# A change to a kernel

A Trainium2 kernel in Tile. Each change is traced through the code before it is run; then its result is given, and at the end why.

## The inputs

From the reference program:

~~~python
D_MODEL = 2048
BATCH = 1
SEQ = 256
DEPTH = 1
MLA_HEADS = 8
Q_LORA = 512
KV_LORA = 512
QK_NOPE = 128
QK_ROPE = 64
V_DIM = 128
ROPE_THETA = 10000.0
Q_BLOCK = 128
DIL_HEADS = 8
DIL_DIM = 128
DIL_PATTERNS = ((128, 1), (512, 4), (2048, 16))
DIL_BLOCK = 64
N_BRANCH = 2
D_FF = -(-8 * D_MODEL // (3 * 256)) * 256
RMS_EPS = 1e-6
NEG_INF = -1e30
D_IN = Q_LORA + KV_LORA + QK_ROPE + 3 * DIL_HEADS * DIL_DIM + N_BRANCH * D_MODEL
kernel_name = "hybrid_mla_dilated_gated_encoder"
_drawn_inputs = setup_inputs
def setup_inputs(seed: int = 0) -> dict:
    key = jax.random.key(seed)
    ks = jax.random.split(key, 22)
    def dense(k, fan_in, fan_out):
        return jax.random.normal(k, (DEPTH, fan_in, fan_out), jnp.float32) * fan_in ** -0.5
    def gain(k, n):
        return 1.0 + 0.05 * jax.random.normal(k, (DEPTH, n), jnp.float32)
    return {
        "x": jax.random.normal(ks[0], (BATCH, SEQ, D_MODEL), jnp.float32),
        "g_mix": gain(ks[1], D_MODEL),
        "w_in": dense(ks[2], D_MODEL, D_IN),
        "b_gate": 0.02 * jax.random.normal(ks[3], (DEPTH, N_BRANCH * D_MODEL), jnp.float32),
        "g_cq": gain(ks[4], Q_LORA),
        "w_uq": dense(ks[5], Q_LORA, MLA_HEADS * (QK_NOPE + QK_ROPE)),
        "g_ckv": gain(ks[6], KV_LORA),
        "w_ukv": dense(ks[7], KV_LORA, MLA_HEADS * (QK_NOPE + V_DIM)),
        "g_q_nope": gain(ks[8], QK_NOPE),
        "g_q_rope": gain(ks[9], QK_ROPE),
        "g_k_nope": gain(ks[10], QK_NOPE),
        "g_k_rope": gain(ks[11], QK_ROPE),
        "g_q_dil": gain(ks[12], DIL_DIM),
        "g_k_dil": gain(ks[13], DIL_DIM),
        "w_o_mla": dense(ks[14], MLA_HEADS * V_DIM, D_MODEL),
        "w_o_dil": dense(ks[15], DIL_HEADS * DIL_DIM, D_MODEL),
        "w_o": dense(ks[16], D_MODEL, D_MODEL),
        "g_ffn": gain(ks[17], D_MODEL),
        "w_gate_up": dense(ks[18], D_MODEL, 2 * D_FF),
        "w_down": dense(ks[19], D_FF, D_MODEL),
    }
def setup_inputs(seed=0):
    import zlib
    import numpy as np
    out = dict(_drawn_inputs(seed))
    spreads = {}
    factors = {'g_mix': 3.71,
     'b_gate': 8.0,
     'g_cq': 8.0,
     'g_ckv': 8.0,
     'g_q_nope': 8.0,
     'g_q_rope': 8.0,
     'g_k_nope': 8.0,
     'g_k_rope': 8.0,
     'g_q_dil': 8.0,
     'g_k_dil': 8.0,
     'g_ffn': 7.393}
    for name, (base, spread) in spreads.items():
        noise = np.random.default_rng([zlib.crc32(name.encode()), seed]).standard_normal(out[name].shape)
        drawn = base * np.exp(spread * noise) if base else spread * noise
        out[name] = __import__('jax').numpy.asarray(drawn.astype(out[name].dtype))
    for name, factor in factors.items():
        out[name] = (out[name] * factor).astype(out[name].dtype)
    return out
~~~

## The kernel

This version passes the check below. Parts that the changes do not touch are left out, as marked.

~~~python
import math
from collections import deque
from contextlib import ExitStack
import numpy as np
import concourse.bass as bass
import concourse.tile as tile
from concourse import mybir
from concourse._compat import with_exitstack
from concourse.masks import make_identity
F32 = mybir.dt.float32
F32R = mybir.dt.float32r
AF = mybir.ActivationFunctionType
ALU = mybir.AluOpType
AX = mybir.AxisListType
PSUM = bass.MemoryType.PSUM
P = 128
S = 256
NT = S // P
DM = 2048
KD = DM // P
QL = 512
KVL = 512
H = 8
NOPE = 128
ROPE = 64
DFF = 5632
EPS = 1e-6
NEG = -1e30
PATTERNS = ((128, 1), (512, 4), (2048, 16))
MLA_SCALE = (NOPE + ROPE) ** -0.5
DIL_SCALE = 128 ** -0.5
OFF_B = QL + KVL
OFF_GATE = OFF_B + ROPE + 3 * H * 128
CK = 2
AHEAD = 3
class Job:
    def __init__(self, gen, after=()):
        self.gen, self.after, self.ready, self.done = gen, tuple(after), 0, False
    def runnable(self, step):
        return not self.done and self.ready <= step and all(a.done for a in self.after)
    def advance(self, step):
        try:
            gap = next(self.gen)
            self.ready = step + gap
        except StopIteration:
            self.done = True
    def finish(self, step):
        for a in self.after:
            a.finish(step)
        while not self.done:
            self.advance(step)
class Group:
    def __init__(self, w, c0, n, ks, lhs, evac, needs=None, sizes=None):
# ... lines 54 to 75 stand in the diff
        return pss.tile([P, 1024], F32, name=name, tag="side")
    def f32(ap):
        return ap.bitcast(F32)
    xd = a["x"][0].rearrange("(t p) d -> p t d", p=P)
    od = out[0].rearrange("(t p) d -> p t d", p=P)
# ... lines 81 to 112 stand in the diff
        n = math.prod(ss.shape[1:])
        v = small(list(ss.shape), name + "_v")
        r = small(list(ss.shape), name)
        nc.gpsimd.tensor_scalar(v, ss, 1.0 / d, EPS, op0=ALU.mult, op1=ALU.add)
        flat = (lambda z: z) if len(ss.shape) == 2 else (lambda z: z.rearrange("p a b -> p (a b)"))
        nc.gpsimd.tensor_tensor(flat(r), flat(v), mhalf[:, :n], op=ALU.pow)
        return r
    def split_evac(hi, lo, ps, scale=None):
        if scale is None:
            nc.scalar.copy(hi, ps)
            nc.vector.tensor_sub(lo, ps, f32(hi))
        else:
            nc.scalar.activation(hi, ps, AF.Copy, scale=scale)
            nc.vector.scalar_tensor_tensor(lo, ps, scale, f32(hi), op0=ALU.mult, op1=ALU.subtract)
    class Act:
        def __init__(self, name, nk):
            self.name, self.nk = name, nk
            self.h, self.l = {}, {}
        def tiles(self, q):
            if q not in self.h:
                self.h[q] = t4([P, 4, S], f"{self.name}h{q}", F32R)
                self.l[q] = t4([P, 4, S], f"{self.name}l{q}", F32R)
            return self.h[q], self.l[q]
        def __call__(self, k):
            return self.h[k // 4][:, k % 4, :], self.l[k // 4][:, k % 4, :]
    def transpose_in(act, k0, nk, src, gname=None):
        ps = side(f"tr_{act.name}{k0}").rearrange("p (k s) -> p k s", s=S)
        for k in range(nk):
            for t in range(NT):
                nc.tensor.transpose(ps[:, k, t * P:(t + 1) * P], src(t, k0 + k), ident)
        h, l = act.tiles(k0 // 4)
        o = k0 % 4
        if gname is None:
            for i in range(0, nk, 2):
                j = min(i + 2, nk)
                split_evac(h[:, o + i:o + j], l[:, o + i:o + j], ps[:, i:j])
        else:
            for k in range(nk):
# ... lines 151 to 170 stand in the diff
    limited = deque()
    lat, cT, latjob = {}, {"cq": Act("cqT", 4), "ckv": Act("ckvT", 4)}, {}
    def evac_lat(which):
        def evac(ps, step):
            xstat.finish(step)
            c = t4([P, NT, 512], which)
            ss = small([P, NT], "ss" + which)
            sq = t4([P, NT, 512], "sq" + which)
# ... lines 179 to 191 stand in the diff
    segs = (("kr", 0, ROPE), ("qd", ROPE, 1024), ("kd", ROPE + 1024, 1024), ("vd", ROPE + 2048, 1024))
# ... lines 193 to 201 stand in the diff
    bdone = {}
    def evac_b(j):
        lo, hi = 448 * j, 448 * (j + 1)
        def evac(ps, step):
            for n, o, w in segs:
                b, e = max(lo, o), min(hi, o + w)
# ... lines 208 to 253 stand in the diff
    gr = small([P, 2, ROPE], "gr")
    rt = small([P, 4, NT, ROPE], "rt")
    tab = {}
    def load_late():
        nc.sync.dma_start(cosd, a["cosd"].rearrange("(t p) d -> p t d", p=P))
        nc.sync.dma_start(sind, a["sind"].rearrange("(t p) d -> p t d", p=P))
        for i, n in enumerate(("g_q_rope", "g_k_rope")):
            src = a[n][0]
# ... lines 262 to 308 stand in the diff
        ss = small([P, NT], "ss_kr")
        sq = small([P, NT, ROPE], "sq_kr")
        for t in range(NT):
# ... lines 312 to 322 stand in the diff
        yield 2
        ps = side("krps").rearrange("p (v s) -> p v s", s=S)
        for v in range(2):
            for t in range(NT):
                nc.tensor.transpose(ps[:, v, t * P:(t + 1) * P], km[:, t, v], ident)
# ... lines 328 to 335 stand in the diff
        nc.tensor.matmul(ps, ah, bl, start=False, stop=False)
# ... lines 337 to 399 stand in the diff
                for t in range(NT):
                    nc.tensor.transpose(ps[:, e, c, t * P:(t + 1) * P], pr[:, 2 * e + t, c * P:(c + 1) * P], ident)
        th, tl = t4([P, 2, 2, S], nm + "th", F32R), t4([P, 2, 2, S], nm + "tl", F32R)
        for e in range(2):
            split_evac(th[:, e], tl[:, e], ps[:, e])
        yield 2
# ... lines 406 to 429 stand in the diff
        b = sp.tile([P, 512], F32, name=f"bias{c}", tag="bias", bufs=2)
        src = a["b_gate"][0]
        nc.sync.dma_start(b, bass.AP(tensor=src.tensor, offset=src.offset + c * 512, ap=[[0, P], [1, 512]]))
        gbias[c] = b
    def gate_evac(ps, c, name):
        z = t4([P, NT, 512], name)
        for t in range(NT):
            nc.vector.scalar_tensor_tensor(z[:, t], ps[:, t], st["x"][:, t:t + 1], gbias[c], op0=ALU.mult, op1=ALU.add)
        return z
    def evac_g0(j):
        def evac(ps, step):
            g0[j] = gate_evac(ps, j, f"g0_{j}")
        return evac
    def evac_ya(j):
        def evac(ps, step):
            nc.scalar.activation(g0[j], g0[j], AF.Sigmoid)
            nc.vector.tensor_mul(g0[j], ps, g0[j])
        return evac
    def evac_g1(j):
        def evac(ps, step):
            tj[j] = gate_evac(ps, 4 + j, f"g1_{j}")
            nc.scalar.activation(tj[j], tj[j], AF.Sigmoid)
        return evac
    def evac_yb(j):
        def evac(ps, step):
            nc.vector.tensor_mul(tj[j], ps, tj[j])
            nc.vector.tensor_add(tj[j], tj[j], g0[j])
            def job():
                transpose_in(mT, 4 * j, 4, lambda t, k: tj[j][:, t, (k % 4) * P:(k % 4 + 1) * P])
                return
                yield
            mjobs[j] = Job(job())
            mjobs[j].ready = step + 2
            jobs.append(mjobs[j])
        return evac
    x1, hT, hjobs, xres = {}, Act("hT", KD), {}, {}
    ss2 = small([P, NT, 4], "ss2")
    def load_xres(j):
        xres[j] = t4([P, NT, 512], f"xres{j}")
        nc.sync.dma_start(xres[j], xd[:, :, j * 512:(j + 1) * 512])
    def evac_wo(j):
        def evac(ps, step):
            x1[j] = t4([P, NT, 512], f"x1_{j}")
            nc.vector.tensor_add(x1[j], ps, xres[j])
            sq = t4([P, NT, 512], f"sq1_{j}")
            for t in range(NT):
                nc.scalar.activation(sq[:, t], x1[j][:, t], AF.Square, accum_out=ss2[:, t, j:j + 1])
            def job():
                transpose_in(hT, 4 * j, 4, lambda t, k: x1[j][:, t, (k % 4) * P:(k % 4 + 1) * P], "g_ffn")
                return
                yield
            hjobs[j] = Job(job())
            hjobs[j].ready = step + 2
            jobs.append(hjobs[j])
            if j == 3:
                s = small([P, NT], "ss2s")
                nc.vector.tensor_reduce(s, ss2, axis=AX.X, op=ALU.add)
                st["2"] = rstd_of(s, DM, "r2")
        return evac
    sg, hidT, djobs = {}, {}, {}
    def evac_gate(half, i):
        def evac(ps, step):
            z = t4([P, NT, 512], f"sg{half}_{i}")
            for t in range(NT):
                nc.scalar.activation(z[:, t], ps[:, t], AF.Silu, scale=st["2"][:, t:t + 1])
            sg[half, i] = z
        return evac
    def evac_up(half, i):
        def evac(ps, step):
            z = sg[half, i]
            for t in range(NT):
                nc.vector.scalar_tensor_tensor(z[:, t], ps[:, t], st["2"][:, t:t + 1], z[:, t], op0=ALU.mult, op1=ALU.mult)
            def job():
                transpose_in(hidT[half], 4 * i, 4, lambda t, k: z[:, t, (k % 4) * P:(k % 4 + 1) * P])
                return
                yield
            djobs[half, i] = Job(job())
            djobs[half, i].ready = step + 2
            jobs.append(djobs[half, i])
        return evac
    def evac_down(half, j):
        def evac(ps, step):
            nc.vector.tensor_add(x1[j], ps, x1[j])
            if half == 1:
                nc.sync.dma_start(od[:, :, j * 512:(j + 1) * 512], x1[j])
        return evac
    groups = []
    need_x = {k: (lambda k=k: [xjobs[k // 2]]) for k in range(KD)}
    def g_in(c0, n, evac, needs=None, sizes=None):
        groups.append(Group(W["w_in"], c0, n, range(KD), xT, evac, needs or need_x, sizes))
    def g_b(j):
        g_in(OFF_B + 448 * j, 448, evac_b(j))
    g_in(0, 512, evac_lat("cq"), sizes=[1, 1, 2, 2, 2, 2, 2, 2, 2])
    g_in(512, 512, evac_lat("ckv"))
# ... lines 524 to 541 stand in the diff
    halves = (range(0, 6), range(6, 11))
    for half, js in enumerate(halves):
        hidT[half] = Act(f"hid{half}", 4 * len(js))
        for i, j in enumerate(js):
            nh = {k: (lambda k=k: [hjobs[k // 4]]) for k in range(KD)}
            groups.append(Group(W["w_gate_up"], 512 * j, 512, range(KD), hT, evac_gate(half, i), nh))
            groups.append(Group(W["w_gate_up"], DFF + 512 * j, 512, range(KD), hT, evac_up(half, i), nh))
        for j in range(4):
            wd = W["w_down"][js[0] * 512:(js[-1] + 1) * 512]
            groups.append(Group(wd, 512 * j, 512, range(4 * len(js)), hidT[half], evac_down(half, j),
                                {k: (lambda k=k, half=half: [djobs[half, k // 4]]) for k in range(4 * len(js))}))
    chunks = []
    for gi, g in enumerate(groups):
        ks, sizes = list(g.ks), list(g.sizes or [])
        while ks:
            n = sizes.pop(0) if sizes else CK
            chunks.append((g, gi, ks[:n], ks[0] == g.ks[0], len(ks) <= n))
            ks = ks[n:]
    wt, parts, gps = {}, {}, {}
    first_chunk = {}
# ... lines 562 to 570 stand in the diff
        src = g.w[ks[0] * P:(ks[-1] + 1) * P, g.c0:g.c0 + g.n]
        nc.sync.dma_start(t, src.rearrange("(k p) n -> p k n", p=P))
        wt[i] = t
    def split(i):
        g, gi, ks, _, _ = chunks[i]
        t = wt.pop(i)
        h = wp.tile([P, len(ks), g.n], F32R, name=f"wh{i}", tag="wh")
        l = wp.tile([P, len(ks), g.n], F32R, name=f"wl{i}", tag="wl")
        nc.scalar.copy(h, t)
        nc.vector.tensor_sub(l, t, f32(h))
        parts[i] = (h, l)
    def needs_of(i):
        g, gi, ks, _, _ = chunks[i]
        return [j for k in ks if k in g.needs for j in g.needs[k]()]
    def products(i):
        g, gi, ks, first, last = chunks[i]
        if first:
            gps[gi] = psm.tile([P, NT, 512], F32, name=f"g{gi}", tag="main")
        ps = gps[gi]
        h, l = parts.pop(i)
        for n, k in enumerate(ks):
            ah, al = g.lhs(k)
            for t in range(NT):
                s = slice(t * P, (t + 1) * P)
                mm3(ps[:, t, :g.n], ah[:, s], al[:, s], h[:, n], l[:, n], first and n == 0, last and n == len(ks) - 1)
        return ps
    names = [g.evac.__qualname__ for g in groups]
    def gidx(fn_name, nth=0):
        return [i for i, n in enumerate(names) if f".{fn_name}." in n][nth]
    def at(gi, fn, ahead=8):
        early.setdefault(max(0, first_chunk[gi] - ahead), []).append(fn)
    at(gidx("evac_b"), load_late)
    def load_tab():
        tab["t"] = t4([P, 2, NT, S], "tab").rearrange("p c t s -> p c (t s)")
        nc.sync.dma_start(tab["t"].rearrange("p c (t s) -> p c t s", t=NT),
                          a["tab"].rearrange("c (t p) s -> p c t s", p=P))
    at(gidx("evac_b", 5), load_tab)
    for j in range(4):
        at(gidx("evac_g0", j), lambda j=j: load_bias(j))
        at(gidx("evac_g1", j), lambda j=j: load_bias(4 + j))
# ... lines 611 to 631 stand in the diff
            fn()
        if i + AHEAD + 1 < n:
            load(i + AHEAD + 1)
        if i + 1 < n and chunks[i][1] == 0:
            for j in needs_of(i + 1):
                j.finish(i)
        for j in needs_of(i):
            j.finish(i)
        if i + AHEAD < n:
            split(i + AHEAD)
        ps = products(i)
        g, gi, _, _, last = chunks[i]
        if last:
            g.evac(ps, i)
            if gi in after_evac:
                after_evac[gi]()
            for nme in ("qd", "kd"):
                if bdone[nme].done and prep[nme] not in jobs and not prep[nme].done and nme not in st:
                    st[nme] = True
                    jobs.append(prep[nme])
        ran = 0
        while jobs and jobs[0].done:
            jobs.popleft()
        for j in list(jobs):
            if ran < 1 and j.runnable(i):
                j.advance(i)
                ran += 1
        while limited and limited[0].done:
            limited.popleft()
        for j in list(limited)[:2]:
            if ran < 1 and j.runnable(i):
                j.advance(i)
                ran += 1
    assert not any(not j.done for j in jobs) and not limited
_INS = ["x", "g_mix", "w_in", "b_gate", "g_cq", "w_uq", "g_ckv", "w_ukv", "g_q_nope", "g_q_rope", "g_k_nope",
        "g_k_rope", "g_q_dil", "g_k_dil", "w_o_mla", "w_o_dil", "w_o", "g_ffn", "w_gate_up", "w_down"]
def _tables():
    f = np.float32
    inv = np.power(f(10000.0), -np.arange(0, ROPE, 2, dtype=f) / f(ROPE)).astype(f)
    ang = np.arange(S, dtype=f)[:, None] * inv[None, :]
    cos, sin = np.cos(ang).astype(f), np.sin(ang).astype(f)
    d = np.abs(np.arange(S)[:, None] - np.arange(S)[None, :])
    count = np.zeros((S, S), np.int64)
    for window, dil in PATTERNS:
        count += (d % dil == 0) & (d // dil <= window // (2 * dil))
    logc = np.where(count > 0, np.log(np.maximum(count, 1).astype(np.float64)), NEG).astype(f)
    return {
        "cosd": np.concatenate([cos, cos], 1),
        "sind": np.concatenate([sin, sin], 1),
        "tab": np.stack([d.astype(f), logc]),
    }
def kernel(**inputs):
    import concourse.bacc as _bacc
# ... lines 685 to 688 left out
    for name, arr in given.items():
        arrays[f"in_{name}_dram"] = arr
        args[name] = nc.dram_tensor(f"in_{name}_dram", arr.shape, mybir.dt.from_np(arr.dtype), kind="ExternalInput").ap()
    out = nc.dram_tensor("out_0_dram", (1, S, DM), F32, kind="ExternalOutput").ap()
# ... lines 693 to 696 left out
~~~

## The check

Each version is built for the chip and then run in the instruction-level simulator with its race detector on. The run must end, and the outputs must be finite and agree with the reference within bounds. A version can fail by a data race, a semaphore race, a deadlock, NaN or inf, wrong values, a read of memory that it has not written, or a refusal by the build. The simulator fills memory that was never written with NaN and refuses most reads of bytes that still belong to an earlier tile. Tile gives a tile its slot at its first write; tiles of one tag take their slots in the order in which the code first writes them, while other ready work may be reordered; a deadlock over slots is found when the kernel is built.

## Change 1, to the kernel above

~~~diff
--- before.py
+++ after.py
@@ -54,22 +54,25 @@
         self.w, self.c0, self.n, self.ks = w, c0, n, ks
         self.lhs, self.evac, self.needs = lhs, evac, needs or {}
         self.sizes = sizes
+class Flag:
+    def __init__(self):
+        self.done = False
+    def finish(self, step):
+        assert self.done
+    def advance(self, step):
+        pass
 @with_exitstack
 def layer_kernel(ctx: ExitStack, tc: tile.TileContext, a: dict, out: bass.AP):
     nc = tc.nc
     cp = ctx.enter_context(tc.tile_pool(name="cp", bufs=1))
     wp = ctx.enter_context(tc.tile_pool(name="wp", bufs=AHEAD + 1))
-    tp = ctx.enter_context(tc.tile_pool(name="tp", bufs=33))
+    tp = ctx.enter_context(tc.tile_pool(name="tp", bufs=34))
     sp = ctx.enter_context(tc.tile_pool(name="sp", bufs=4))
     psm = ctx.enter_context(tc.tile_pool(name="psm", bufs=2, space=PSUM))
     pss = ctx.enter_context(tc.tile_pool(name="pss", bufs=2, space=PSUM))
     ctx.enter_context(tc.manual_schedule())
     def t4(shape, name, dt=F32):
         return tp.tile(shape, dt, name=name, tag="t4")
-    def t2(shape, name, dt=F32):
-        return sp.tile(shape, dt, name=name, tag="t2")
-    def t1(shape, name, dt=F32):
-        return sp.tile(shape, dt, name=name, tag="t1")
     def small(shape, name):
         return cp.tile(shape, F32, name=name)
     def side(name):
@@ -81,32 +84,40 @@
     W = {n: a[n][0] for n in ("w_in", "w_uq", "w_ukv", "w_o_mla", "w_o_dil", "w_o", "w_gate_up", "w_down")}
     ident = small([P, P], "ident")
     make_identity(nc, ident)
-    rows = [("g_mix", KD), ("g_cq", 4), ("g_ckv", 4), ("g_q_nope", 1), ("g_k_nope", 1),
-            ("g_q_dil", 1), ("g_k_dil", 1), ("g_ffn", KD)]
+    mhalf = small([P, 32], "mhalf")
+    nc.gpsimd.memset(mhalf, -0.5)
+    rows = [("g_cq", 4), ("g_ckv", 4), ("g_q_nope", 1), ("g_k_nope", 1), ("g_q_dil", 1), ("g_k_dil", 1), ("g_ffn", KD)]
     nrow = sum(n for _, n in rows)
-    grow = small([nrow, P], "grow")
+    gmix_rows, grow = small([KD, P], "gmix_rows"), small([nrow, P], "grow")
+    gmix, gcol = small([P, KD], "gmix"), small([P, nrow + 2], "gcol")
     gat, r0 = {}, 0
     for name, n in rows:
-        nc.sync.dma_start(grow[r0:r0 + n, :], a[name][0].rearrange("(k p) -> k p", p=P))
         gat[name] = r0
         r0 += n
-    xn = [[t4([P, 1024], f"xn{t}{c}") for c in range(2)] for t in range(NT)]
-    def load_x(c, lo, hi):
-        for t in range(NT):
-            nc.sync.dma_start(xn[t][c][:, lo:hi], xd[:, t, c * 1024 + lo:c * 1024 + hi])
-    load_x(0, 0, 256)
-    gcol = small([P, nrow + 2], "gcol")
-    mhalf = small([P, 32], "mhalf")
-    nc.gpsimd.memset(mhalf, -0.5)
+    def load_rows():
+        for name, n in rows:
+            nc.gpsimd.dma_start(grow[gat[name]:gat[name] + n, :], a[name][0].rearrange("(k p) -> k p", p=P))
+    xn = [t4([P, NT, 512], f"xn{c}") for c in range(4)]
+    def load_x(lo, hi):
+        nc.sync.dma_start(xn[lo // 512][:, :, lo % 512:(hi - 1) % 512 + 1], xd[:, :, lo:hi])
+    nc.gpsimd.dma_start(gmix_rows, a["g_mix"][0].rearrange("(k p) -> k p", p=P))
+    load_x(0, 256)
     pg = side("pg")
-    nc.tensor.transpose(pg[:, :nrow], grow, ident[:nrow, :nrow])
-    nc.scalar.copy(gcol[:, :nrow], pg[:, :nrow])
-    nc.vector.tensor_mul(gcol[:, nrow:nrow + 1], gcol[:, gat["g_q_nope"]:gat["g_q_nope"] + 1],
-                         gcol[:, gat["g_k_nope"]:gat["g_k_nope"] + 1])
-    nc.vector.tensor_mul(gcol[:, nrow + 1:nrow + 2], gcol[:, gat["g_q_dil"]:gat["g_q_dil"] + 1],
-                         gcol[:, gat["g_k_dil"]:gat["g_k_dil"] + 1])
+    nc.tensor.transpose(pg[:, :KD], gmix_rows, ident[:KD, :KD])
+    nc.scalar.copy(gmix, pg[:, :KD])
     gqk_mla, gqk_dil = gcol[:, nrow:nrow + 1], gcol[:, nrow + 1:nrow + 2]
+    def job_gains():
+        pg = side("pg2")
+        nc.tensor.transpose(pg[:, :nrow], grow, ident[:nrow, :nrow])
+        nc.scalar.copy(gcol[:, :nrow], pg[:, :nrow])
+        nc.vector.tensor_mul(gqk_mla, gain("g_q_nope", 0), gain("g_k_nope", 0))
+        nc.vector.tensor_mul(gqk_dil, gain("g_q_dil", 0), gain("g_k_dil", 0))
+        return
+        yield
+    gains = Job(job_gains())
     def gain(name, k):
+        if name == "g_mix":
+            return gmix[:, k:k + 1]
         i = gat[name] + k
         return gcol[:, i:i + 1]
     def rstd_of(ss, d, name):
@@ -151,20 +162,20 @@
                 split_evac(h[:, o + k], l[:, o + k], ps[:, k], gain(gname, k0 + k))
     xT = Act("xT", KD)
     def job_x(k0, nk):
-        transpose_in(xT, k0, nk, lambda t, k: xn[t][k // 8][:, (k % 8) * P:(k % 8 + 1) * P], "g_mix")
+        transpose_in(xT, k0, nk, lambda t, k: xn[k // 4][:, t, (k % 4) * P:(k % 4 + 1) * P], "g_mix")
         return
         yield
     xjobs = [Job(job_x(k, 2)) for k in range(0, KD, 2)]
-    ssx = small([P, NT, 2], "ssx")
+    ssx = small([P, NT, 4], "ssx")
     st = {}
     def job_xstat():
-        for c in range(2):
-            for t in range(NT):
-                sq = t4([P, 1024], f"sqx{t}{c}")
-                nc.scalar.activation(sq, xn[t][c], AF.Square, accum_out=ssx[:, t, c:c + 1])
-                yield 1
+        for c in range(4):
+            sq = t4([P, NT, 512], f"sqx{c}")
+            for t in range(NT):
+                nc.scalar.activation(sq[:, t], xn[c][:, t], AF.Square, accum_out=ssx[:, t, c:c + 1])
+            yield 1
         s2 = small([P, NT], "ssx2")
-        nc.vector.tensor_add(s2, ssx[:, :, 0], ssx[:, :, 1])
+        nc.vector.tensor_reduce(s2, ssx, axis=AX.X, op=ALU.add)
         st["x"] = rstd_of(s2, DM, "rx")
     xstat = Job(job_xstat())
     jobs = deque()
@@ -179,13 +190,15 @@
             for t in range(NT):
                 nc.vector.tensor_scalar_mul(c[:, t], ps[:, t], st["x"][:, t:t + 1])
                 nc.scalar.activation(sq[:, t], c[:, t], AF.Square, accum_out=ss[:, t:t + 1])
+            lat[which] = c
             st[which] = rstd_of(ss, 512, "r" + which)
             def job():
                 for k0 in (0, 2):
                     transpose_in(cT[which], k0, 2, lambda t, k: c[:, t, k * P:(k + 1) * P], "g_" + which)
                     if k0 == 0:
                         yield 1
-            latjob[which] = Job(job())
+            latjob[which] = Job(job(), [gains])
+            latjob[which].ready = step + 3
             jobs.append(latjob[which])
         return evac
     pb = {}
@@ -193,9 +206,10 @@
     def seg_tile(n):
         if n not in pb:
             if n == "kr":
-                z = small([P, NT, ROPE], "kr")
-                pb[n] = [z[:, t] for t in range(NT)]
-                st["kr_tile"] = z
+                st["kr_tile"] = small([P, NT, ROPE], "kr")
+                pb[n] = [st["kr_tile"][:, t] for t in range(NT)]
+            elif n == "vd":
+                pb[n] = [[t4([P, 1024], f"{n}{t}{c}", F32R) for c in "hl"] for t in range(NT)]
             else:
                 pb[n] = [t4([P, 1024], f"{n}{t}") for t in range(NT)]
         return pb[n]
@@ -208,46 +222,37 @@
                 if b < e:
                     dst = seg_tile(n)
                     for t in range(NT):
-                        if (j + t) % 2:
-                            nc.vector.tensor_scalar_mul(dst[t][:, b - o:e - o], ps[:, t, b - lo:e - lo], st["x"][:, t:t + 1])
+                        src, r = ps[:, t, b - lo:e - lo], st["x"][:, t:t + 1]
+                        if n == "vd":
+                            split_evac(dst[t][0][:, b - o:e - o], dst[t][1][:, b - o:e - o], src, r)
                         else:
-                            nc.scalar.activation(dst[t][:, b - o:e - o], ps[:, t, b - lo:e - lo], AF.Copy,
-                                                 scale=st["x"][:, t:t + 1])
+                            nc.scalar.activation(dst[t][:, b - o:e - o], src, AF.Copy, scale=r)
                     if e == o + w:
                         bdone[n].done = True
         return evac
-    class Flag:
-        done = False
-        def finish(self, step):
-            assert self.done
     for n in ("kr", "qd", "kd", "vd"):
         bdone[n] = Flag()
     mla = {}
-    def evac_uq(j):
-        def evac(ps, step):
-            if j == 0:
-                mla["qn"] = [t4([P, H, NOPE], f"qn{t}") for t in range(NT)]
-                mla["qr"] = t4([P, NT, H, ROPE], "qr")
+    def evac_uq(p):
+        def evac(ps, step):
+            mla["qk", p] = t4([P, 2, NT, 2, NOPE], f"qk{p}")
+            mla["r", p] = t4([P, 4, NT, 2, ROPE], f"aux{p}")
             v = ps[:, :, :384].rearrange("p t (h d) -> p t h d", h=2)
             for t in range(NT):
                 r = st["cq"][:, t:t + 1]
-                nc.vector.tensor_scalar_mul(mla["qn"][t][:, 2 * j:2 * j + 2], v[:, t, :, :NOPE], r)
-                nc.scalar.activation(mla["qr"][:, t, 2 * j:2 * j + 2], v[:, t, :, NOPE:], AF.Copy, scale=r)
-            if j == 3:
-                jobs.append(prep["q"])
-        return evac
-    def evac_ukv(j):
-        def evac(ps, step):
-            if j == 0:
-                mla["kn"] = [t4([P, H, NOPE], f"kn{t}") for t in range(NT)]
-                mla["v"] = [t4([P, H, 128], f"v{t}") for t in range(NT)]
+                nc.scalar.activation(mla["qk", p][:, 0, t], v[:, t, :, :NOPE], AF.Copy, scale=r)
+                nc.vector.tensor_scalar_mul(mla["r", p][:, 0, t], v[:, t, :, NOPE:], r)
+        return evac
+    def evac_ukv(p):
+        def evac(ps, step):
+            mla["v", p] = t4([P, 2, NT, 2, 128], f"v{p}", F32R)
             v = ps.rearrange("p t (h d) -> p t h d", h=2)
             for t in range(NT):
                 r = st["ckv"][:, t:t + 1]
-                nc.vector.tensor_scalar_mul(mla["kn"][t][:, 2 * j:2 * j + 2], v[:, t, :, :NOPE], r)
-                nc.scalar.activation(mla["v"][t][:, 2 * j:2 * j + 2], v[:, t, :, NOPE:], AF.Copy, scale=r)
-            if j == 3:
-                jobs.append(prep["k"])
+                nc.scalar.activation(mla["qk", p][:, 1, t], v[:, t, :, :NOPE], AF.Copy, scale=r)
+                split_evac(mla["v", p][:, 0, t], mla["v", p][:, 1, t], v[:, t, :, NOPE:], r)
+            attn["mla", p].ready = step + 1
+            limited.append(attn["mla", p])
         return evac
     cosd = small([P, NT, ROPE], "cosd")
     sind = small([P, NT, ROPE], "sind")
@@ -262,47 +267,14 @@
             nc.sync.dma_start(gr[:, i, :], bass.AP(tensor=src.tensor, offset=src.offset, ap=[[0, P], [1, ROPE]]))
             for m, tb in enumerate((cosd, sind)):
                 nc.vector.tensor_mul(rt[:, 2 * i + m], tb, gr[:, i, None, :].to_broadcast([P, NT, ROPE]))
-    def head_norm(tiles, name, d, ss_done=None):
-        nh = tiles[0].shape[1]
-        ss = small([P, NT, nh], "ss_" + name)
-        for t in range(NT):
-            sq = t4([P, nh, d], f"sq_{name}{t}")
-            nc.scalar.activation(sq, tiles[t], AF.Square)
-            nc.vector.tensor_reduce(ss[:, t], sq, axis=AX.X, op=ALU.add)
-        return ss
-    def scale_heads(tiles, r):
-        for t in range(NT):
-            nh, d = tiles[t].shape[1:]
-            nc.vector.tensor_mul(tiles[t], tiles[t], r[:, t, :, None].to_broadcast([P, nh, d]))
-    def rope(x, nh, i, name):
+    def rope(x, A, B, nh, i):
         c = rt[:, 2 * i, :, None, :].to_broadcast([P, NT, nh, ROPE])
         s = rt[:, 2 * i + 1, :, None, :].to_broadcast([P, NT, nh, ROPE])
-        A = t4([P, NT, nh, ROPE], name + "A")
-        B = t4([P, NT, nh, ROPE], name + "B")
         nc.vector.tensor_mul(A, x, c)
         nc.vector.tensor_mul(B, x, s)
         h = ROPE // 2
         nc.vector.tensor_sub(x[..., :h], A[..., :h], B[..., h:])
         nc.vector.tensor_add(x[..., h:], B[..., :h], A[..., h:])
-    def job_prep_q():
-        ss = head_norm(mla["qn"], "qn", NOPE)
-        yield 1
-        ssr = small([P, NT, H], "ss_qr")
-        sq = t4([P, NT, H, ROPE], "sq_qr")
-        nc.scalar.activation(sq, mla["qr"], AF.Square)
-        nc.vector.tensor_reduce(ssr, sq, axis=AX.X, op=ALU.add)
-        rn = rstd_of(ss, NOPE, "r_qn")
-        rr = rstd_of(ssr, ROPE, "r_qr")
-        yield 2
-        scale_heads(mla["qn"], rn)
-        yield 1
-        nc.vector.tensor_mul(mla["qr"], mla["qr"], rr[:, :, :, None].to_broadcast([P, NT, H, ROPE]))
-        rope(mla["qr"], H, 0, "ropeq")
-    def job_prep_k():
-        ss = head_norm(mla["kn"], "kn", NOPE)
-        rn = rstd_of(ss, NOPE, "r_kn")
-        yield 2
-        scale_heads(mla["kn"], rn)
     krT = {}
     def job_prep_kr():
         kr = st["kr_tile"]
@@ -312,11 +284,12 @@
             nc.scalar.activation(sq[:, t], kr[:, t], AF.Square, accum_out=ss[:, t:t + 1])
         r = rstd_of(ss, ROPE, "r_kr")
         yield 2
-        x = t1([P, NT, 1, ROPE], "krx")
+        aux = t4([P, 4, NT, 2, ROPE], "auxk")
+        x = aux[:, 0, :, :1]
         for t in range(NT):
             nc.vector.tensor_scalar_mul(x[:, t, 0], kr[:, t], r[:, t:t + 1])
-        rope(x, 1, 1, "ropek")
-        km = t2([P, NT, 2, 128], "krm")
+        rope(x, aux[:, 1, :, :1], aux[:, 2, :, :1], 1, 1)
+        km = t4([P, NT, 2, 128], "krm")
         nc.gpsimd.memset(km, 0.0)
         nc.vector.tensor_copy(km[:, :, 0, :ROPE], x[:, :, 0])
         nc.vector.tensor_copy(km[:, :, 1, ROPE:], x[:, :, 0])
@@ -328,8 +301,7 @@
         krT["h"] = cp.tile([P, 2, S], F32R, name="krTh")
         krT["l"] = cp.tile([P, 2, S], F32R, name="krTl")
         split_evac(krT["h"], krT["l"], ps[:, :2])
-    prep = {"q": Job(job_prep_q()), "k": Job(job_prep_k()), "kr": Job(job_prep_kr(), [bdone["kr"]])}
-    Flag.advance = lambda self, step: None
+    prep = {"kr": Job(job_prep_kr(), [bdone["kr"]])}
     oT = {"mla": Act("oaT", H), "dil": Act("obT", H)}
     def mm3(ps, ah, al, bh, bl, first, last):
         nc.tensor.matmul(ps, ah, bh, start=first, stop=False)
@@ -337,63 +309,83 @@
         nc.tensor.matmul(ps, al, bh, start=False, stop=last)
     def job_attn(kind, p):
         h0 = 2 * p
+        nm = f"{kind}{p}"
         if kind == "mla":
-            q, k, v, g, sc = mla["qn"], mla["kn"], mla["v"], gqk_mla, MLA_SCALE
+            qk, aux = mla["qk", p], mla["r", p]
+            ss, v, r = (small([P, 12], f"{nm}{c}") for c in ("ss", "vv", "rr"))
+            sq = t4([P, 2, NT, 2, NOPE], nm + "sq")
+            for c in range(2):
+                nc.scalar.activation(sq[:, c], qk[:, c], AF.Square)
+            nc.scalar.activation(aux[:, 1], aux[:, 0], AF.Square)
+            nc.vector.tensor_reduce(ss[:, :8], sq.rearrange("p c t h d -> p (c t h) d"), axis=AX.X, op=ALU.add)
+            nc.vector.tensor_reduce(ss[:, 8:], aux[:, 1].rearrange("p t h d -> p (t h) d"), axis=AX.X, op=ALU.add)
+            for b, e, d in ((0, 8, NOPE), (8, 12, ROPE)):
+                nc.gpsimd.tensor_scalar(v[:, b:e], ss[:, b:e], 1.0 / d, EPS, op0=ALU.mult, op1=ALU.add)
+            nc.gpsimd.tensor_tensor(r, v, mhalf[:, :12], op=ALU.pow)
+            yield 2
+            z = qk.rearrange("p c t h d -> p (c t h) d")
+            nc.vector.tensor_mul(z, z, r[:, :8, None].to_broadcast([P, 8, NOPE]))
+            z = aux[:, 0].rearrange("p t h d -> p (t h) d")
+            nc.vector.tensor_mul(z, z, r[:, 8:, None].to_broadcast([P, 4, ROPE]))
+            rope(aux[:, 0], aux[:, 1], aux[:, 2], 2, 0)
+            yield 2
+            q, k = ([qk[:, c, t] for t in range(NT)] for c in range(2))
+            g, sc = gqk_mla, MLA_SCALE
+            vh, vl = ([mla["v", p][:, c, t] for t in range(NT)] for c in range(2))
         else:
-            q, k, v = ([z.rearrange("p (h d) -> p h d", h=H) for z in pb[n]] for n in ("qd", "kd", "vd"))
-            g, sc = gqk_dil, DIL_SCALE
-        nm = f"{kind}{p}"
+            q, k = ([z.rearrange("p (h d) -> p h d", h=H)[:, h0:h0 + 2] for z in pb[n]] for n in ("qd", "kd"))
+            vh, vl = ([pb["vd"][t][c].rearrange("p (h d) -> p h d", h=H)[:, h0:h0 + 2] for t in range(NT)]
+                      for c in range(2))
+            g = gqk_dil
         ps = side(nm + "qk").rearrange("p (c h s) -> p c h s", c=2, h=2)
         for c, z in enumerate((q, k)):
             for e in range(2):
                 for t in range(NT):
-                    nc.tensor.transpose(ps[:, c, e, t * P:(t + 1) * P], z[t][:, h0 + e], ident)
+                    nc.tensor.transpose(ps[:, c, e, t * P:(t + 1) * P], z[t][:, e], ident)
         qh, ql = t4([P, 2, 2, S], nm + "qkh", F32R), t4([P, 2, 2, S], nm + "qkl", F32R)
         split_evac(qh[:, 0], ql[:, 0], ps[:, 0], g)
         split_evac(qh[:, 1], ql[:, 1], ps[:, 1])
+        yield 1
         if kind == "mla":
             pr = side(nm + "r")
             for t in range(NT):
-                nc.tensor.transpose(pr[:, t * P:(t + 1) * P],
-                                    mla["qr"][:, t, h0:h0 + 2].rearrange("p h d -> p (h d)"), ident)
-            rh, rl = t1([P, S], nm + "rh", F32R), t1([P, S], nm + "rl", F32R)
-            split_evac(rh, rl, pr[:, :S])
+                nc.tensor.transpose(pr[:, t * P:(t + 1) * P], aux[:, 0, t].rearrange("p h d -> p (h d)"), ident)
+            rhl = sp.tile([P, 2, S], F32R, name=nm + "rhl", tag="rhl", bufs=2)
+            split_evac(rhl[:, 0], rhl[:, 1], pr[:, :S])
         else:
             A = t4([P, 2, NT, S], nm + "A")
             for e in range(2):
                 slope = 2.0 ** (-8.0 * (h0 + e + 1) / H)
                 nc.vector.scalar_tensor_tensor(A[:, e], tab["t"][:, 0], -slope, tab["t"][:, 1],
                                                op0=ALU.mult, op1=ALU.add)
-        vh, vl = t2([P, NT, 2, 128], nm + "vh", F32R), t2([P, NT, 2, 128], nm + "vl", F32R)
-        for t in range(NT):
-            nc.scalar.copy(vh[:, t], v[t][:, h0:h0 + 2])
-            nc.vector.tensor_sub(vl[:, t], v[t][:, h0:h0 + 2], f32(vh[:, t]))
-        yield 2
+        yield 1
         ps = side(nm + "s").rearrange("p (h t s) -> p h t s", h=2, t=NT)
         for e in range(2):
             for t in range(NT):
                 s = slice(t * P, (t + 1) * P)
                 mm3(ps[:, e, t], qh[:, 0, e, s], ql[:, 0, e, s], qh[:, 1, e], ql[:, 1, e], True, kind != "mla")
                 if kind == "mla":
-                    mm3(ps[:, e, t], rh[:, s], rl[:, s], krT["h"][:, e], krT["l"][:, e], False, True)
+                    mm3(ps[:, e, t], rhl[:, 0, s], rhl[:, 1, s], krT["h"][:, e], krT["l"][:, e], False, True)
         pr = t4([P, 4, S], nm + "p")
         sv = ps.rearrange("p h t s -> p (h t) s")
-        mx = sp.tile([P, 3, 4], F32, name=nm + "mx", tag="mx")
+        mx = sp.tile([P, 4, 4], F32, name=nm + "mx", tag="mx")
         if kind == "mla":
             src, esc = sv, sc
         else:
-            nc.vector.scalar_tensor_tensor(pr.rearrange("p a s -> p (a s)"), sv.rearrange("p a s -> p (a s)"), sc,
-                                           A.rearrange("p h t s -> p (h t s)"), op0=ALU.mult, op1=ALU.add)
+            for e in range(2):
+                for t in range(NT):
+                    nc.vector.scalar_tensor_tensor(pr[:, 2 * e + t], sv[:, 2 * e + t], st["rqd"][:, t, h0 + e:h0 + e + 1],
+                                                   A[:, e, t], op0=ALU.mult, op1=ALU.add)
             src, esc = pr, 1.0
         nc.vector.tensor_reduce(mx[:, 0], src, axis=AX.X, op=ALU.max)
         nc.vector.tensor_scalar_mul(mx[:, 1], mx[:, 0], -esc)
         for i in range(4):
             nc.scalar.activation(pr[:, i], src[:, i], AF.Exp, bias=mx[:, 1, i:i + 1], scale=esc,
                                  accum_out=mx[:, 2, i:i + 1])
-        rl_ = sp.tile([P, 4], F32, name=nm + "rl", tag="rl")
-        nc.vector.reciprocal(rl_, mx[:, 2])
-        nc.vector.tensor_mul(pr, pr, rl_[:, :, None].to_broadcast([P, 4, S]))
-        yield 3
+        yield 1
+        nc.vector.reciprocal(mx[:, 3], mx[:, 2])
+        nc.vector.tensor_mul(pr, pr, mx[:, 3, :, None].to_broadcast([P, 4, S]))
+        yield 1
         ps = side(nm + "pt").rearrange("p (h c s) -> p h c s", h=2, c=2)
         for e in range(2):
             for c in range(2):
@@ -406,24 +398,33 @@
         ps = side(nm + "o").rearrange("p (h s) -> p h s", s=S)
         for e in range(2):
             for c in range(2):
-                mm3(ps[:, e], vh[:, c, e], vl[:, c, e], th[:, e, c], tl[:, e, c], c == 0, c == 1)
+                mm3(ps[:, e], vh[c][:, e], vl[c][:, e], th[:, e, c], tl[:, e, c], c == 0, c == 1)
         oh, ol = oT[kind].tiles(p // 2)
         o = (p % 2) * 2
         split_evac(oh[:, o:o + 2], ol[:, o:o + 2], ps[:, :2])
     def job_prep_dil(n):
         z = [t.rearrange("p (h d) -> p h d", h=H) for t in pb[n]]
-        ss = head_norm(z, n, 128)
+        ss = small([P, NT, H], "ss_" + n)
+        for t in range(NT):
+            sq = t4([P, H, 128], f"sq_{n}{t}")
+            nc.scalar.activation(sq, z[t], AF.Square)
+            nc.vector.tensor_reduce(ss[:, t], sq, axis=AX.X, op=ALU.add)
+            yield 1
         r = rstd_of(ss, 128, "r_" + n)
         yield 2
-        scale_heads(z, r)
+        if n == "qd":
+            st["rqd"] = small([P, NT, H], "rqd")
+            nc.vector.tensor_scalar_mul(st["rqd"], r, DIL_SCALE)
+        else:
+            for t in range(NT):
+                nc.vector.tensor_mul(z[t], z[t], r[:, t, :, None].to_broadcast([P, H, 128]))
+                yield 1
     for n in ("qd", "kd"):
         prep[n] = Job(job_prep_dil(n), [bdone[n]])
     attn = {}
     for p in range(4):
-        attn["mla", p] = Job(job_attn("mla", p), [prep["q"], prep["k"], prep["kr"]])
-    for p in range(4):
+        attn["mla", p] = Job(job_attn("mla", p), [prep["kr"], gains])
         attn["dil", p] = Job(job_attn("dil", p), [prep["qd"], prep["kd"], bdone["vd"]])
-    limited.extend(attn.values())
     g0, tj, mT, gbias = {}, {}, Act("mT", KD), {}
     mjobs = {}
     def load_bias(c):
@@ -524,18 +525,24 @@
     g_b(0)
     for j in range(4):
         groups.append(Group(W["w_uq"], 384 * j, 384, range(4), cT["cq"], evac_uq(j), {0: lambda: [latjob["cq"]]}))
-    for j in range(4):
         groups.append(Group(W["w_ukv"], 512 * j, 512, range(4), cT["ckv"], evac_ukv(j), {0: lambda: [latjob["ckv"]]}))
-    for j in range(1, 7):
-        g_b(j)
+        g_b(j + 1)
+    g_b(5)
+    g_b(6)
     for j in range(4):
         g_in(OFF_GATE + 512 * j, 512, evac_g0(j))
-    for j in range(4):
+    def out_mla(j):
         groups.append(Group(W["w_o_mla"], 512 * j, 512, range(H), oT["mla"], evac_ya(j),
                             {k: (lambda k=k: [attn["mla", k // 2]]) for k in range(H)}))
-        g_in(OFF_GATE + 2048 + 512 * j, 512, evac_g1(j))
+    def out_dil(j):
         groups.append(Group(W["w_o_dil"], 512 * j, 512, range(H), oT["dil"], evac_yb(j),
                             {k: (lambda k=k: [attn["dil", k // 2]]) for k in range(H)}))
+    for j in range(4):
+        out_mla(j)
+        g_in(OFF_GATE + 2048 + 512 * j, 512, evac_g1(j))
+        if j:
+            out_dil(j - 1)
+    out_dil(3)
     for j in range(4):
         groups.append(Group(W["w_o"], 512 * j, 512, range(KD), mT, evac_wo(j),
                             {k: (lambda k=k: [mjobs[k // 4]]) for k in range(KD)}))
@@ -562,9 +569,6 @@
     for i, c in enumerate(chunks):
         first_chunk.setdefault(c[1], i)
     early = {}
-    def at_group(pred, fn, ahead=6):
-        gi = next(i for i, g in enumerate(groups) if pred(i, g))
-        early.setdefault(max(0, first_chunk[gi] - ahead), []).append(fn)
     def load(i):
         g, gi, ks, _, _ = chunks[i]
         t = wp.tile([P, len(ks), g.n], F32, name=f"w{i}", tag="w")
@@ -611,21 +615,26 @@
         at(gidx("evac_wo", j), lambda j=j: load_xres(j))
     after_evac = {}
     after_evac[gidx("evac_b", 0)] = lambda: jobs.append(prep["kr"])
+    after_evac[gidx("evac_b", 6)] = lambda: limited.extend(attn["dil", p] for p in range(4))
     n = len(chunks)
     for i in range(min(AHEAD + 1, n)):
         load(i)
         if i == 0:
-            load_x(0, 256, 512)
+            load_x(256, 512)
         if i == 1:
-            load_x(0, 512, 1024)
+            load_x(512, 1024)
         if i == 2:
-            load_x(1, 0, 1024)
+            load_x(1024, 1536)
+        if i == 3:
+            load_x(1536, 2048)
+            load_rows()
     xjobs[0].finish(0)
     for i in range(min(AHEAD, n)):
         split(i)
         if i + 1 < 2:
             xjobs[i + 1].finish(0)
-    jobs.append(xstat)
+    jobs.extend((gains, xstat))
+    gains.ready = 5
     xstat.ready = 6
     for i in range(n):
         for fn in early.get(i, ()):
~~~

### Trace

1. Inventory in diff order.
 - `Flag` becomes a class with instance state, and `tp` goes from 33 to 34 slots of tag "t4". Tags "t1" and "t2" go.
 - Gains: `gmix_rows`/`gmix` at start; `grow` [28,128] and `gcol` [P,30] move into `job_gains` (PSUM "side").
 - `xn` becomes four [P,2,512] tiles, and `ssx` becomes [P,2,4].
 - `evac_lat` delays its job; "vd" becomes four F32R tiles written by `split_evac`.
 - `evac_uq`/`evac_ukv` keep one `qk`, `r`, `v` per head pair; the norm and rope move into `job_attn`. `auxk` and `krm` become t4 tiles.
 - `job_attn` gets new yields, tag "rhl" (2 slots), a four-row `mx`, and dilated scores scaled by `st["rqd"]`.
 - `job_prep_dil` splits. Group order, `limited` filling and the start-up loads change.

2. Does SBUF still fit? t4 grows by 4 KiB. "t2" (4 × 2 KiB) and "t1" (4 × 1 KiB) leave, and "rhl" adds 2 × 2 KiB. The pools other than `cp` shrink by about 4 KiB. `cp` gains `gmix_rows` (512 B), `gmix`, and twelve 48-byte smalls, and loses several others. The total falls, so space closes. Every new t4 shape holds at most 1024 floats: 2·2·2·128, 4·2·2·64, 2·512.

3. Are the x bytes loaded before use? `load_x(0, 256)` and `load_x(256, 512)` give `xn[0]` columns 0:256 and 256:512, since (511 % 512)+1 = 512. The later three calls fill `xn[1]`, `xn[2]`, `xn[3]`. `job_x` for k=15 reads `xn[3][:, t, 384:512]`. All loads are written by the end of the first four trips, before `xjobs[0].finish(0)`. `ssx[:, t, c:c + 1]` covers all eight entries before `tensor_reduce`, and `evac_lat` calls `xstat.finish(step)` before it reads `st["x"]`.

4. Could a gain column be read before it exists? `g_mix` uses `gmix`, written at start. `load_rows` fills rows 0..27 (4+4+1+1+1+1+16) before the main loop. `gains.ready = 5` puts it at step 5, and `latjob` and the mla jobs name it in `after`; `finish` walks `after`. The dil jobs do not name it directly, yet they enter `limited` only after b6. `gain` is defined before the first call of the generator. All readers of `gcol` follow.

5. Chunk numbers: cq 0–8, ckv 9–16, b0 17–24, uq0 25–26, ukv0 27–28, b1 29–36, uq1 37–38, ukv1 39–40, b2 41–48, and so on to uq3 61–62, ukv3 63–64, b4 65–72, b5 73–80, b6 81–88, g0 89–120, then out_mla/g1/out_dil to 184, w_o 185–216. latjob cq runs at 11 and 12, ckv at 19 and 20. `prep["kr"]` runs at 24, 26, 28; `load_late` was at step 9, so `rt` exists.

6. Jobs by hand, one advance per step. mla0: 29, 31, 33, 34, 35, 36, 37, 39. mla1 starts at 41; `prep["qd"]` takes 48, 49, 50, 52, so mla1 ends at 55 with mla2 begun at 54. mla2 ends at 64. mla3 starts at 65, is delayed by `prep["kd"]` (72–78), and ends at 81. dil0 runs 88–94, dil1 93–100, dil2 99–106, dil3 105–112. Every job ends before out_mla at 121 needs it, and `limited` empties.

7. Do 34 t4 slots suffice in write order?
 - Step 54: xT 8, cT 4, qd 2, kd 2, mla1's qk/aux/v at most 3, mla2's 3, th/tl 2, sq 1, oaT 2: 27.
 - Step 74: xT 8, qd/kd 4, vd 4, tab 1, mla3 3, pr and temporaries about 4, oaT 4, sq 1: 29.
 - Step 108 (dil3 scores): xT 8, qd/kd 4, vd 4, tab at most 1, oaT 4, obT 4, g0 2, qkh/qkl/A/pr 4: 31.
 - Step 148: xT 8, oaT 4, obT 4, g0 4, tj 2: 22.
 - The FFN part: x1 4, hT 8, hid0 12 and a few more.
 None reaches 34; no slot cycle follows.

8. Other tags. "rhl" lives from one section to the next, so one at a time. `mx` lives two sections, with 4 slots. "bias": bias0 loads at 81, bias1 at 89, bias2 at 97 after bias0's last read at 96; bias4 at 117, bias5 at 129, bias6 at 145 after bias5's read at 144. Two slots hold. Each "side" tile is written and read inside one section with no yield between, so two suffice. PSUM stays 4+4 banks.

9. Are the accumulation groups safe? The Trainium skill's PSUM page says a `first_mm` matmul clears the bits of its whole bank in the written quadrants. Score halves t=0 and t=1 share a bank. For mla, `mm3(..., True, kind != "mla")` and then `mm3(..., False, True)` finish t=0 before t=1 starts. In the PV step, e=0 finishes both c before e=1. No open partial sum is cut.

10. Is the mla normalisation indexed the same way? `ss[:, :8]` follows (c t h), and `z` uses the same order with `r[:, :8]`. `ss[:, 8:]` follows (t h), as does `r[:, 8:]`. The divisors are 128 for 0–8 and 64 for 8–12. `aux[:, 1]` holds squares, is reduced, and is then reused as rope's A; `aux[:, 2]` is B. `aux[:, 3]` is never read. `evac_uq` wrote `qk[:, 0]` and `r[:, 0]`, and `evac_ukv` wrote `qk[:, 1]` before the job joins `limited`.

11. Is scaling scores by `rqd` equal to scaling q? The stationary operand is `qh[:, 0, e, s]`, so PSUM rows are the queries of block t. The scalar `st["rqd"][:, t, h0 + e:h0 + e + 1]` is per query and already contains `DIL_SCALE`; the gain acts along d on q. Equal up to rounding. `sc` is unset for dil but only read under mla. `rqd` is written at step 52, before 90.

12. V operands: `vh[c][:, e]` is [keys of block c, 128], matching `th[:, e, c]`. b4 covers 1792:2240, so vd columns 0:128; b5 and b6 complete 128:1024. `bdone["vd"]` is set at 88, and the dil jobs are added after that.

13. Engine legality: the `Copy` activation with a [P,1] scale and DVE `scalar_tensor_tensor` take one PSUM input each. GpSimd touches no PSUM (it works on `ss`, `v`, `r`, `mhalf`, `krm` and the like, and its DMAs go to SBUF), as the skill's PSUM page requires. The in-place DVE multiplies use full-overlap operands. Semaphores belong to Tile, so no manual wait was removed.

14. Weighing: no place leads to a failure. The riskiest new access is the per-pair `qk`/`aux` reuse alongside 34 t4 slots; step 108's count of 31 closes the slots, and `limited.append(attn["mla", p])` after both writes closes the reads. Residual risk sits in unprinted lines and unseen builder limits. The forecast is a pass.

Verdict before the run: it passes the check (chance of passing: 88 in 100).

### Result

The version passed the check.

## Why change 1 passed

A near version was refused by the build:

~~~text
ValueError: Not enough space for pool "sp" with 8.25 kb per partition, max_allocated=0 in MemoryType.SB. There was 7.8125 kb per partition left
  Pool allocated at kernel.py:70
  line 703, in kernel: layer_kernel(tc, args, out)
~~~

From that version to this one:

~~~diff
--- before.py
+++ after.py
@@ -67,5 +67,5 @@
     cp = ctx.enter_context(tc.tile_pool(name="cp", bufs=1))
     wp = ctx.enter_context(tc.tile_pool(name="wp", bufs=AHEAD + 1))
-    tp = ctx.enter_context(tc.tile_pool(name="tp", bufs=35))
+    tp = ctx.enter_context(tc.tile_pool(name="tp", bufs=34))
     sp = ctx.enter_context(tc.tile_pool(name="sp", bufs=4))
     psm = ctx.enter_context(tc.tile_pool(name="psm", bufs=2, space=PSUM))
~~~

The tightest place is SBUF space. `tp` now holds `bufs=34` slots of tag "t4", each 4 KiB per partition (1024 floats), so 136 KiB.

The near version differs only in `bufs=35`. Its message says `sp` needs 8.25 KiB and 7.8125 KiB is left, a shortfall of 0.4375 KiB. One slot fewer frees 4 KiB, so 11.8125 KiB is left and 3.5625 KiB stays spare after `sp`.

The 8.25 KiB follows from the code: "rhl" 2 × 2 KiB, "mx" 4 × 64 B, "bias" 2 × 2 KiB. The change affords the extra `tp` slot because `sp` loses "t2" (4 × 2 KiB) and "t1" (4 × 1 KiB) and gains only the 4 KiB of "rhl".

The other side also holds: the trace's walk counts at most 31 t4 tiles live (at the scores of dil3, an overcount), so 34 slots leave no slot cycle, as the pass confirms. The deciding rule, that a pool's slots must fit in what earlier pools leave, comes from the message; the sizes come from the code.

The trace in hindsight. The forecast was right. Step 2 decided it, with step 7's slot counts. Step 7 is wrong in its count for step 108: `qd` and `kd` are last read by dil3's transposes at step 105 and `tab` at step 107, so about 26 tiles are live there, and the fullest point is about 29 at step 105; the error is on the safe side. Step 1 is loose: `grow` and `gcol` are still declared at the start, and only the transpose and the writes of `gcol` move into `job_gains`. Step 2 is thin: it closes space by "The total falls" without summing `cp`. Recounted, `cp` grows by roughly 0.6 KiB before padding, against the 4 KiB the other pools give back, so the direction holds. It never formed the margin, which is 3.5625 KiB, less than one t4 slot. Step 7 uses "about 4" for temporaries, a guess. Step 5's `kr` times can be read in full from the kernel and the diff. The pass settles the doubts over slots and space, which are decided in the build; it says nothing about a run on the chip.

To carry over. When a change raises `bufs` on a pool of 4 KiB slots while removing tags from another pool, add both pools in bytes and compare the spare space with one slot, as well as counting the live tiles.
